# A change to a kernel

A Trainium2 kernel in raw Bass. Each change is traced through the code before it is run; then its result is given, and at the end why.

## The inputs

From the reference program:

~~~python
D_MODEL = 1024
BATCH = 1
SEQ = 512
DEPTH = 1
HG_HEADS = 8
HG_DK = 128
HG_DV = D_MODEL // HG_HEADS
HG_CHUNK = 64
RET_HEADS = 8
RET_DV = D_MODEL // RET_HEADS
RET_DK = RET_DV // 2
RET_CHUNK = 128
ROPE_BASE = 10000.0
EPS = 1e-6
HG_Q = HG_HEADS * HG_DK
HG_V = HG_HEADS * HG_DV
RET_Q = RET_HEADS * RET_DK
RET_V = RET_HEADS * RET_DV
SPLITS = [HG_Q, HG_Q, HG_V, HG_V, RET_Q, RET_Q, RET_V, RET_V, D_MODEL, D_MODEL]
D_IN = sum(SPLITS)
DEPTH_2 = 2
N_A_LAYERS = DEPTH_2 // 2
N_B_LAYERS = DEPTH_2 - N_A_LAYERS
CONV_WIDTH = 31
HEAD_DIM = 64
N_HEADS = D_MODEL // HEAD_DIM
N_KV_HEADS = N_HEADS // 4
GROUP = N_HEADS // N_KV_HEADS
WINDOW = 128
BLOCK = 128
N_BUCKETS = 32
MAX_DISTANCE = 128
D_FF = -(-8 * D_MODEL // (3 * 256)) * 256
NEG_INF = -1e30
_drawn_inputs = setup_inputs
def setup_inputs(seed=0):
    out = dict(first_inputs(seed))
    for name, value in second_inputs(seed + 1).items():
        if name != "x":
            out[name + "_2"] = value
    return out
def setup_inputs(seed=0):
    import zlib
    import numpy as np
    out = dict(_drawn_inputs(seed))
    spreads = {}
    factors = {'norm_g': 3.268,
     'b_ada': 3.12,
     'hg_lb_logits': 7.003,
     'hg_norm_g': 8.0,
     'ret_norm_g': 8.0,
     'conv_b_pw1_2': 3.627,
     'conv_ln_b_2': 3.868,
     'norm_kv_2': 4.274,
     'sinks_2': 8.0}
    for name, (base, spread) in spreads.items():
        noise = np.random.default_rng([zlib.crc32(name.encode()), seed]).standard_normal(out[name].shape)
        drawn = base * np.exp(spread * noise) if base else spread * noise
        out[name] = __import__('jax').numpy.asarray(drawn.astype(out[name].dtype))
    for name, factor in factors.items():
        out[name] = (out[name] * factor).astype(out[name].dtype)
    return out
~~~

## The kernel

This version passes the check below. Parts that the changes do not touch are left out, as marked.

~~~python
from contextlib import ExitStack
import numpy as np
import concourse.bass as bass
from concourse import mybir
F32 = mybir.dt.float32
F32R = mybir.dt.float32r
I32 = mybir.dt.int32
ACT = mybir.ActivationFunctionType
ALU = mybir.AluOpType
AX_X = mybir.AxisListType.X
P = 128
T = 512
# ... lines 13 to 26 left out
FF_PARTS = (8, 8, 6)
MIXED_PARTS = 2
def ff_order():
    order, starts = [], [sum(FF_PARTS[:part]) for part in range(len(FF_PARTS))]
    for part, n in enumerate(FF_PARTS):
# ... lines 32 to 35 left out
FF_ORDER, FF_STARTS = ff_order()
FF_PAIRS = len(FF_ORDER)
FF_MIXES = sum(FF_PARTS[:MIXED_PARTS]) // 2
HALF = KC // 2
TH = T // 2
PAIRED = tuple(c + h * HALF for c in range(HALF) for h in range(2))
# ... lines 42 to 62 left out
    done, bank, last, order, runs, n = {c: 0 for c in DVE_CHUNKS}, {}, {}, [], [], 0
# ... lines 64 to 85 left out
GROUP = P // FOLD
# ... lines 87 to 96 left out
    for layer in range(2):
# ... lines 98 to 121 left out
class Steps:
    def __init__(self, eng, sem):
        self.eng, self.sem = eng, sem
# ... lines 125 to 130 left out
    def mark(self, ins):
        ins.then_inc(self.sem, 1)
        self.local += 1
        return self.local
    def wait(self, local=None):
        v = self.base + (self.local if local is None else local)
        self.eng.wait_ge(self.sem, v if self.i is None else self.i * self.per + v)
    def done(self, ins):
        self.mark(ins)
        self.wait()
def program(nc, weights, ada_in, xT, x_turned, vec_in, sinks_in, rel_in, ret_tab, lvl_in, eye_in, tri_in, hot_in, ident_in, taps_in,
            rel_scratch, glu_scratch, outT):
    ctx = ExitStack()
    with ctx:
        def sb(name, shape, dt=F32, where=ctx):
            return where.enter_context(nc.sbuf_tensor(name, shape, dt))
        def sem(name):
            return ctx.enter_context(nc.semaphore(name))
# ... lines 149 to 172 left out
        sq = sb("sq", [P, 2, T])
        lnv = sb("lnv", [P, T])
        rstd = sb("rstd", [P, T])
        hbuf = sb("hbuf", [P, 4, T])
        sink = sb("sink", [P, AH])
        sink_neg = sb("sink_neg", [P, AH])
        first = ExitStack()
# ... lines 180 to 219 left out
        second = ExitStack()
# ... lines 221 to 226 left out
        res = sb("res", [P, KC, T], where=second)
# ... lines 228 to 268 left out
        gps = ctx.enter_context(nc.psum_tensor("gps", [P, SLOTS, T], F32))
        aps = ctx.enter_context(nc.psum_tensor("aps", [P, 4, T], F32))
# ... lines 271 to 276 left out
        evicted = [sem(f"evicted{j}") for j in range(SLOTS)]
# ... lines 278 to 292 left out
        made = sem("made")
# ... lines 294 to 371 left out
        block_high = sem("block_high")
        block_ready = sem("block_ready")
        mix_made = sem("mix_made")
        mix_high = sem("mix_high")
        mix_ready = sem("mix_ready")
        silu_ready = sem("silu_ready")
# ... lines 378 to 384 stand in the diff
        half_added = sem("half_added")
        y_ready = sem("y_ready")
        out_done = sem("out_done")
        def vcol(name, c=0):
            return vec[:, VEC[name] + c:VEC[name] + c + 1]
        def vdyn(name, c):
# ... lines 391 to 409 left out
        products = [hbuf[:, 0, :], hbuf[:, 1, :], hbuf[:, 2, :], sq[:, 0, :], sq[:, 1, :]]
# ... lines 411 to 420 left out
        FIRST_SQUARES = [sq[:, 0, :], sq[:, 1, :]] + [hbuf[:, n, :] for n in range(4)]
        HALVES = (slice(0, TH), slice(TH, T))
        LAST_ROWS = [(c, HALVES[0]) for c in range(KC - 2)] + [(c, slice(0, T)) for c in range(KC - 2, KC)] + [(c, HALVES[1]) for c in range(KC - 2)]
        LAST_BANKS = (gps[:, 3, 0:TH], gps[:, 0, TH:])
        X_MIX, X_CONV_IN, X_PW2, X_KV, X_Q = range(5)
        UP_SUM, UP_ROW, GATE_ROW = ((aps[:, 2, 0:TH], gps[:, 2, 0:TH]), (aps[:, 3, 0:TH], gps[:, 3, 0:TH]), (gps[:, 0, :], gps[:, 1, :]))
        UP_ROWS = (aps[:, 2:4, 0:TH], gps[:, 2:4, 0:TH])
        NORM_BANK = gps[:, 1, :]
        MIX_BANKS, BLOCK_BANKS = aps[:, 0:2, :], aps[:, 2:4, :]
        MIX_T2, MIX_T3, MIX_T1, MIX_T4 = (MIX_BANKS[:, n // 2, n % 2 * TH:(n % 2 + 1) * TH] for n in range(4))
        SQUARES = [sq[:, 0, :], sq[:, 1, :]] + [squares[:, n, :] for n in range(5)] + [hbuf[:, 0, :]]
        def staged(f):
            return gps[:, 0:2, :] if f % FF_PAIRS == 0 else aps[:, 0:2, :]
        def block_bank(c):
            return hbuf[:, 2, :] if c == KC - 2 else BLOCK_BANKS[:, c % 2, :]
        def halves(ap):
            return ap.rearrange("p (a t) -> p a t", a=2)
        def blocks_of(w, s, sums=None):
            a, b = w[:, 2 * s, :], w[:, 2 * s + 1, :]
            made = {} if sums is None else {f"sum{n}": sums[:, s, at, :] for at, n in enumerate((1, 2, 4))}
            return {"w11": a[:, 0:T], "w12": a[:, T:], "diff": b[:, 0:T], "w22": b[:, T:], **made}
        hidden_mix = (xa_mix, xb_mix)
        def hid_single(m):
            at = 3 * 4 * TH if m == 0 else 4 * TH + (m - 1) * 2 * TH
            return (hid_bottom if m == 0 else hid_top)[:, at:at + 2 * TH].rearrange("p (h t) -> p h t", h=2)
        def hid_double(m):
            at = m * 4 * TH if m < 3 else 0
            return (hid_bottom if m < 3 else hid_top)[:, at:at + 4 * TH].rearrange("p (b h t) -> p b h t", b=2, h=2)
        def hid_mix(layer, m, h):
            return hidden_mix[layer][:, :, m, h, :].rearrange("p (a b) t -> p a b t", a=2)
# ... lines 451 to 456 stand in the diff
        U_KEYS = 7
        U_SC = (8, 9)
        U_STATE = 10
        U_AV = ((11, 12), (22, 23))
        U_NORM = ((13, 14), (24, 25))
        USES = (7, 7, 6, 6)
        block = ctx.enter_context(nc.Block())
        @block.sync
        def _(sp):
# ... lines 466 to 512 left out
            def ffn(layer):
                f0, up, down = layer * FF_PAIRS, START[f"up{layer}"], START[f"down{layer}"]
                loads(up, up + 1)
                for m in range(FF_PAIRS // 2):
                    loads_behind_sums(up + 1 + m, f0 + 2 * m)
# ... lines 518 to 527 left out
        def _(pool):
            TT = nc.gpsimd.tensor_tensor
            for j in range(SLOTS):
                pool.sem_inc(lo_ready[j], 1)
            def w_low(I, j):
                pool.wait_ge(hi_ready[j], I + 1)
                TT(w_lo[:, j, :], w_raw[:, j, :], w_hi[:, j, :].bitcast(F32), ALU.subtract).then_inc(lo_ready[j], 1)
            for j in range(3):
                w_low(0, j)
            with pool.Fori(0, PAIRS) as p:
                def head_low(e, r):
                    pool.wait_ge(osq_high, p * 4 + (2 * e + r + 1))
                    TT(osq_lo[:, r, :], hbuf[:, 2 + r, :], osq_hi[:, r, :].bitcast(F32), ALU.subtract).then_inc(osq_low, 1)
# ... lines 541 to 548 left out
            TT(lead_lo, mixed[:, 0, :], lead_hi.bitcast(F32), ALU.subtract).then_inc(lead_ready, 1)
# ... lines 550 to 555 left out
            def tap(i):
# ... lines 557 to 560 left out
                if c == SHARED_CHUNK and k == SHARED_AT:
                    pool.wait_ge(conv_done, TAPS_END.index(c) + 1)
# ... lines 563 to 579 left out
            pool.wait_ge(conv_done, TAPS_END.index(DVE_CHUNKS[0]) + 1)
# ... lines 581 to 584 left out
            pool.sem_inc(diff_low, 1)
# ... lines 586 to 589 left out
            def pair_low(I, f, s):
                raw, hi, lo = blocks_of(w_raw, s), blocks_of(w_hi, s, sum_hi), blocks_of(w_lo, s, sum_lo)
                pool.wait_ge(hi_ready[2 * s], I + 1)
                TT(lo["w11"], raw["w11"], hi["w11"].bitcast(F32), ALU.subtract).then_inc(first_low, 1)
                pool.wait_ge(raw_in[2 * s + 1], I * 16 + 16)
                pool.wait_ge(diff_low, f + 1)
                TT(diff[:], raw["w11"], raw["diff"], ALU.subtract).then_inc(diff_made, 1)
                TT(lo["w12"], raw["w12"], hi["w12"].bitcast(F32), ALU.subtract).then_inc(lo_ready[2 * s], 1)
                pool.wait_ge(diff_high, f + 1)
                TT(lo["diff"], diff[:], hi["diff"].bitcast(F32), ALU.subtract).then_inc(diff_low, 1)
                pool.wait_ge(hi_ready[2 * s + 1], I + 1)
                TT(lo["w22"], raw["w22"], hi["w22"].bitcast(F32), ALU.subtract).then_inc(lo_ready[2 * s + 1], 1)
# ... lines 602 to 607 left out
            def hidden_mix_low(layer, part, m):
                pool.wait_ge(hid_mix_high, mixes_before(layer, part) + m + 1)
                TT(hid_mix(layer, m, 1), hid_rows, hid_mix(layer, m, 0).bitcast(F32), ALU.subtract).then_inc(hid_mix_low, 1)
            def ffn(layer):
                f0, up, down = layer * FF_PAIRS, START[f"up{layer}"], START[f"down{layer}"]
# ... lines 613 to 617 left out
                for n in range(2, FF_PAIRS):
                    pair_low(up + n // 2, f0 + n, n % 2)
                    kind, part, k = FF_ORDER[n - 2]
# ... lines 621 to 628 left out
        def _(act):
# ... lines 630 to 817 left out
            nc.scalar.activation(sq[:, 0, :], lnv[:], ACT.Exp, scale=-1.0).then_inc(rstd_ready, 1)
# ... lines 819 to 821 left out
            nc.scalar.activation(sq[:, 0, :], lnv[:], ACT.Exp, scale=-0.5).then_inc(second_ready, 1)
# ... lines 823 to 866 left out
            for c in range(KC):
                act.wait_ge(h_ready, KC + c + 1)
                nc.scalar.activation(xa_hi[:, c, :], hbuf[:, c % 4, :], ACT.Silu, bias=vcol("ln_b", c)).then_inc(xh_ready, 1)
                nc.scalar.activation(conv[:, c, :], hbuf[:, c % 4, :], ACT.Silu, bias=vcol("ln_b", c)).then_inc(silu_done, 1)
            raw, high = [blocks_of(w_raw, s) for s in range(2)], [blocks_of(w_hi, s, sum_hi) for s in range(2)]
            def first_row_high(I, s):
                act.wait_ge(raw_in[2 * s], I * 16 + 16)
                act.wait_ge(tile_done[2 * s], I + 1)
                nc.scalar.copy(w_hi[:, 2 * s, :], w_raw[:, 2 * s, :]).then_inc(hi_ready[2 * s], 1)
            def last_block_high(I, s):
                act.wait_ge(raw_in[2 * s + 1], I * 16 + 16)
                act.wait_ge(tile_done[2 * s + 1], I + 1)
                nc.scalar.copy(high[s]["w22"], raw[s]["w22"]).then_inc(hi_ready[2 * s + 1], 1)
            def sums_high(I, f, s):
                act.wait_ge(tile_done[2 * s + 1], I + 1)
                act.wait_ge(sum_made, 3 * f + 2)
                nc.scalar.copy(sum_hi[:, s, 0:2, :], staged(f)).then_inc(sum_high, 1)
            def last_sum_high(f, s):
                act.wait_ge(sum_made, 3 * f + 3)
                nc.scalar.copy(high[s]["sum4"], staged(f)[:, 0, :]).then_inc(sum_high, 1)
            def diff_to_high(I, f, s):
                act.wait_ge(diff_made, f + 1)
                act.wait_ge(tile_done[2 * s + 1], I + 1)
                nc.scalar.copy(high[s]["diff"], diff[:]).then_inc(diff_high, 1)
            def copied(f, step, dst, src):
                act.wait_ge(product_done, 4 * f + step)
                nc.scalar.copy(dst, src).then_inc(partial_copied, 1)
            def residual_mix(layer, phase, n, x_mix, first_ahead=0):
                gain = lambda c: vcol("norm_ffn", layer * KC + PAIRED[c])
                up, f0 = START[f"up{layer}"], layer * FF_PAIRS
                def scale(c):
# ... lines 898 to 903 left out
                    nc.scalar.mul(block_bank(c), res[:, PAIRED[c], :], gain(c)).then_inc(scaled, 1)
                def top_high(m):
                    nc.scalar.mul(x_blocks[:, 0, m, 0, :], res[:, PAIRED[2 * m], 0:TH], gain(2 * m)).then_inc(block_high, 1)
                def bottom_high(m):
                    nc.scalar.mul(x_blocks[:, 1:3, m, 0, :], halves(res[:, PAIRED[2 * m + 1], :]), gain(2 * m + 1)).then_inc(block_high, 1)
# ... lines 909 to 913 left out
                def mixes_high(m):
                    act.wait_ge(mix_made, HALF * layer + m + 1)
                    nc.scalar.copy(x_mix[:, :, m, 0, :], MIX_BANKS.rearrange("p a (b t) -> p (a b) t", t=TH)).then_inc(mix_high, 1)
                def square(c):
                    nc.scalar.activation(SQUARES[c], res[:, PAIRED[c], :], ACT.Square).then_inc(sq_ready, 1)
# ... lines 919 to 948 left out
                sums_high(up, f0, 0)
                last_block_high(up, 0)
                diff_to_high(up, f0, 0)
# ... lines 952 to 954 left out
                last_sum_high(f0, 0)
# ... lines 956 to 959 left out
                act.wait_ge(sum_low, 2 * f0 + 2)
                copied(f0, 1, GATE_ROW[0][:, 0:TH], UP_ROW[0])
                act.wait_ge(mix_made, HALF * layer + HALF)
                for n in range(2):
                    nc.scalar.copy(x_mix[:, 2 * n:2 * n + 2, HALF - 1, 0, :], halves(MIX_BANKS[:, n, :])).then_inc(mix_high, 1)
                square(7)
            residual_mix(0, "pw2", RMS_FF0, xb_mix, first_ahead=1)
            def ffn(layer, hidden, norm, n_next, gain=None, dst=None):
                f0, up, down = layer * FF_PAIRS, START[f"up{layer}"], START[f"down{layer}"]
# ... lines 969 to 986 stand in the diff
                    copied(f, 1, GATE_ROW[s][:, 0:TH], UP_ROW[s])
                for n in range(FF_PAIRS):
# ... lines 989 to 995 stand in the diff
                    else:
                        w_high(down, 0)
                    if kind == "up":
                        silu(up + (n - 1) // 2, 1 - s)
                    if n > 1:
                        first_copy(f, I, s)
# ... lines 1002 to 1009 stand in the diff
                        sums_high(I1, f + 1, s1)
                    if more:
                        last_block_high(I1, s1)
                        diff_to_high(I1, f + 1, s1)
                    else:
                        w_high(down, 1)
                    copied(f, 4, GATE_ROW[s][:, TH:], UP_ROW[s])
                    if more:
                        last_sum_high(f + 1, s1)
                    if n == 0:
                        rms_finish(norm, bank=NORM_BANK)
# ... lines 1021 to 1033 stand in the diff
                    band = bass.AP(rel_scratch.tensor, P - 1, [[REACH, P], [P * (REACH + 1), AH], [1, BAND]])
                    act.dma_start(bias[:], band).then_inc(bias_in, 16)
                residual(f"down{layer}", n_next, gain, dst, chunks=KC - layer)
            ffn(0, xa_hi, RMS_FF0, RMS_ATTN, lambda c: vcol("norm_kv", c), xb_hi)
            I = START["kv"]
            ahead(I, 0)
# ... lines 1040 to 1048 left out
            act.sem_inc(tile_done[2], 1)
            ahead(I, 3)
            for t in range(NT):
                ins = nc.scalar.mul(vtok[:, t, :], gps[:, 2 + t // 2, (t % 2) * 2 * P:(t % 2 + 1) * 2 * P], r_col[:, 1, t:t + 1])
                if t % 2:
                    ins.then_inc(evicted[2 + t // 2], 1)
            def probs_out(c):
                for e in range(2):
                    hh = 2 * c + e
                    act.wait_ge(pt_full, hh + 1)
                    nc.scalar.copy(pT[:, e, 0:4, :], aps[:, 2 * e, :].rearrange("p (n t) -> p n t", t=P))
                    nc.scalar.copy(pT[:, e, 4:7, :], aps[:, 2 * e + 1, 0:3 * P].rearrange("p (n t) -> p n t", t=P))\
                      .then_inc(pt_ready, 1)
            def attention_high(c):
                act.wait_ge(o_full, c + 1)
                nc.scalar.copy(xb_hi[:, c, :], gps[:, c % SLOTS, :]).then_inc(o_hi, 1)
# ... lines 1065 to 1087 left out
            for h, cols in enumerate(HALVES):
                act.wait_ge(half_added, h + 1)
                nc.scalar.activation(sq[:, 1, cols], res[:, KC - 1, cols], ACT.Square).then_inc(sq_ready, 1)
                act.wait_ge(sum_done, SUMS[RMS_LAST] + h)
                own.done(nc.scalar.activation(lnv[:, cols], aps[:, h, cols], ACT.Ln, bias=eps_col[:], scale=1.0 / D))
                nc.scalar.activation(rstd[:, cols], lnv[:, cols], ACT.Exp, scale=-0.5).then_inc(rstd_ready, 1)
        @block.vector
        def _(dve):
            own = Steps(dve, dve_own)
            TT, TS, STT = nc.vector.tensor_tensor, nc.vector.tensor_scalar, nc.vector.scalar_tensor_tensor
# ... lines 1098 to 1101 left out
            for j in range(SLOTS):
                dve.sem_inc(evicted[j], 1)
                dve.sem_inc(taken[j], 1)
            dve.sem_inc(gates_used, 1)
            dve.sem_inc(mixed_ready, 1)
            dve.sem_inc(rows_free, 2)
            def x_build(src, gain, hi, lo):
                dve.wait_ge(rstd_ready, RMS_LN + 1)
                def h(c):
                    STT(by_tile(hbuf[:, c % 4, :]), by_tile(src[:, c, :]), gain(c), rows_of, ALU.mult, ALU.mult).then_inc(h_ready, 1)
                for c in range(3):
                    h(c)
                for c in range(KC):
                    dve.wait_ge(silu_done, c + 1)
                    TT(lo[:, c, :], src[:, c, :], hi[:, c, :].bitcast(F32), ALU.subtract).then_inc(x_ready, 1)
                    if c + 3 < KC:
                        h(c + 3)
            def gain_low(b, c, gain, hi, lo):
                dve.wait_ge(xh_ready, KC * b + c + 1)
                STT(lo[:, c, :], res[:, c, :], gain(c), hi[:, c, :].bitcast(F32), ALU.mult, ALU.subtract).then_inc(x_ready, 1)
            own.done(nc.vector.memset(lnv[:, 0:P], 1.0))
            TT(ones_r[:], lnv[:, 0:P], lnv[:, 0:P], ALU.mult)
            nc.vector.memset(eps_col[:], EPS).then_inc(made, 1)
# ... lines 1125 to 1131 left out
            TT(lbt[:, 1, :], l1, lbt[:, 2, :], ALU.subtract).then_inc(lb_shift, 1)
# ... lines 1133 to 1152 left out
            def scaled_input(c):
# ... lines 1154 to 1158 left out
                own.wait(gain_at[c])
                STT(hbuf[:, c % 4, :], x0[:, c, :], mix_gain[:, c:c + 1], rstd[:], ALU.mult, ALU.mult).then_inc(h_ready, 1)
# ... lines 1161 to 1178 left out
            with dve.Fori(0, PAIRS) as p:
# ... lines 1180 to 1191 left out
                def exponents(e, inside=None):
# ... lines 1193 to 1198 left out
                    TT(hbuf[:, 0, :].rearrange("p (e a s) -> p e a s", e=2, a=2), view(x, P - 1, [[P + 1, 2], [P, 2], [0, P]]),
                       x.rearrange("p (e a s) -> p e a s", e=2, a=2), ALU.subtract).then_inc(exps_ready, 1)
# ... lines 1201 to 1218 left out
                def carried(u, dst, order, decay=None):
                    b = bank(u)
                    own.done(nc.vector.tensor_copy(dst[:, 0, :], b[:, order[0] * P:(order[0] + 1) * P]))
                    for n in (1, 2):
                        more = b[:, order[n] * P:(order[n] + 1) * P]
                        if decay is None:
                            ins = TT(dst[:, n, :], more, dst[:, n - 1, :], ALU.add)
                        else:
                            ins = STT(dst[:, n, :], dst[:, n - 1, :], decay[n - 1], more, ALU.mult, ALU.add)
# ... lines 1228 to 1232 left out
                def near_levels(e):
                    u = U_LV[e]
                    for n, levels in enumerate(LEVEL_BANKS):
                        b = bank(u + n)
                        dve.sem_inc(passed, 1)
                        for m, level in enumerate(levels):
                            ins = nc.vector.copy_predicated(right(at_near[:], level), close(lvl_mask[:, level, :], level),
# ... lines 1240 to 1374 left out
            def residual(phase, n, scale=None, shift=None, build=None, double=False):
                def add_squares(m):
# ... lines 1377 to 1379 left out
                    ins = TT(lnv[:], sq[:, 0, :] if m == 1 else lnv[:], sq[:, m % 2, :], ALU.add)
                    if double:
                        total = hbuf[:, 2, :]
                        ins = TT(total, hbuf[:, 0, :] if m == 1 else total, hbuf[:, m % 2, :], ALU.add)
# ... lines 1384 to 1389 left out
                for c in range(KC):
# ... lines 1391 to 1397 left out
                    if scale is not None:
                        ins = STT(res[:, c, :], b, scale(c), res[:, c, :], ALU.mult, ALU.add)
                    elif shift is not None:
                        ins = STT(res[:, c, :], b, shift(c), res[:, c, :], ALU.add, ALU.add)
                    else:
                        ins = TT(res[:, c, :], b, res[:, c, :], ALU.add)
# ... lines 1404 to 1416 left out
            TT(lnv[:], rstd[:], sq[:, 0, :], ALU.mult).then_inc(both_ready, 1)
            dve.wait_ge(sq_ready, KC * RMS_FIRST + KC)
            def normed_residual(c):
                STT(res[:, c, :], res[:, c, :], vcol("final_g", c), rstd[:], ALU.mult, ALU.mult).then_inc(res_ready, 1)
            made_at = {}
            def taps(plan):
                for c, k, b, last in plan:
# ... lines 1424 to 1430 left out
                    else:
                        own.wait(made_at[c])
# ... lines 1433 to 1442 left out
            def gate(c, I, j, scaled_at):
                dve.wait_ge(sig_ready, c + 1)
                own.wait(scaled_at)
# ... lines 1446 to 1456 left out
            dve.wait_ge(conv_done, TAPS_END.index(PART_CHUNK) + 1)
# ... lines 1458 to 1473 left out
            def two_sums(I, f, s):
# ... lines 1475 to 1480 left out
                TT(second_sum(f), first_sum(f), raw[s]["w11"], ALU.subtract).then_inc(sum_made, 1)
            def sums_low(f, s):
                dve.wait_ge(sum_high, 2 * f + 1)
                TT(sum_lo[:, s, 0:2, :], staged(f), sum_hi[:, s, 0:2, :].bitcast(F32), ALU.subtract).then_inc(sum_low, 1)
            def last_sum(f, s):
                dve.wait_ge(sum_low, 2 * f + 1)
                TT(first_sum(f), raw[s]["w12"], second_sum(f), ALU.subtract).then_inc(sum_made, 1)
            def last_sum_low(f, s):
                dve.wait_ge(sum_high, 2 * f + 2)
                TT(last_low[s], first_sum(f), last_high[s].bitcast(F32), ALU.subtract).then_inc(sum_low, 1)
            def residual_mix(layer, phase, n, x_mix, shift=None):
                up, f0 = START[f"up{layer}"], layer * FF_PAIRS
                gain = lambda c: vcol("norm_ffn", layer * KC + PAIRED[c])
                second = lambda c: res[:, PAIRED[c], TH:]
                first = lambda c: res[:, PAIRED[c], 0:TH]
                made = {}
                def evict(c):
                    I, j, chunk = START[phase] + c // SLOTS, c % SLOTS, PAIRED[c]
                    b = full(I, j)
                    if shift is not None:
                        ins = STT(res[:, chunk, :], b, shift(chunk), res[:, chunk, :], ALU.add, ALU.add)
                    else:
                        ins = TT(res[:, chunk, :], b, res[:, chunk, :], ALU.add)
                    ins.then_inc(evicted[j], 1)
                def evicted_before(c):
                    dve.wait_ge(evicted[c % SLOTS], START[phase] + c // SLOTS + 2)
                def top_low(m):
                    dve.wait_ge(block_high, KC * layer + 2 * m + 1)
                    TT(x_blocks[:, 0, m, 1, :], block_bank(2 * m)[:, 0:TH], x_blocks[:, 0, m, 0, :].bitcast(F32), ALU.subtract).then_inc(block_ready, 1)
                def bottom_low(m):
# ... lines 1511 to 1513 left out
                    if m < HALF - 1:
                        ins = TT(x_blocks[:, 1:3, m, 1, :], halves(block_bank(c)), high, ALU.subtract)
                    else:
                        ins = STT(x_blocks[:, 1:3, m, 1, :], halves(res[:, PAIRED[c], :]), gain(c), high, ALU.mult, ALU.subtract)
                    ins.then_inc(block_ready, 1)
                def first_mix(m):
# ... lines 1520 to 1524 left out
                    made[m] = own.mark(STT(MIX_T1, second(c), gain(c), block_bank(c)[:, 0:TH], ALU.mult, ALU.subtract))
                def mix(m):
                    c = 2 * m + 1
                    evicted_before(c)
                    own.wait(made[m])
                    at = own.mark(STT(MIX_T2, second(c), gain(c), MIX_T1, ALU.mult, ALU.subtract))
                    STT(MIX_T3, second(c), gain(c), block_bank(c - 1)[:, TH:], ALU.mult, ALU.subtract)
                    own.wait(at)
                    STT(MIX_T4, first(c), gain(c), MIX_T2, ALU.mult, ALU.subtract).then_inc(mix_made, 1)
                def mix_low(m, first=0, last=HALF, step=1):
                    dve.wait_ge(mix_high, (HALF + 1) * layer + m + step)
                    mixes = MIX_BANKS.rearrange("p a (b t) -> p (a b) t", t=TH)[:, first:last]
                    TT(x_mix[:, first:last, m, 1, :], mixes, x_mix[:, first:last, m, 0, :].bitcast(F32), ALU.subtract).then_inc(mix_ready, 1)
# ... lines 1538 to 1559 left out
                two_sums(up, f0, 0)
                bottom_low(2)
                mix_low(2)
                sums_low(f0, 0)
                last_sum(f0, 0)
# ... lines 1565 to 1567 left out
                last_sum_low(f0, 0)
# ... lines 1569 to 1574 left out
                two_sums(up, f0 + 1, 1)
            residual_mix(0, "pw2", RMS_FF0, xb_mix, shift=lambda c: vcol("b_pw2", c))
            def ffn(layer, hidden_hi, hidden_lo, norm, n_next, build=None):
                f0, up, down = layer * FF_PAIRS, START[f"up{layer}"], START[f"down{layer}"]
                def rows_taken(s):
                    if s == 1:
                        for j in (2, 3):
                            dve.sem_inc(evicted[j], 1)
                def gate_and_up(n, part, k):
                    f, I, s = f0 + n, up + n // 2, n % 2
                    if n == 0:
                        dve.wait_ge(rstd_ready, norm + 1)
                    dve.wait_ge(tile_done[2 * s + 1], I + 2)
                    TT(sq[:, s, :], GATE_ROW[s], rstd[:], ALU.mult).then_inc(evicted[s], 1)
                    own.done(TT(UP_ROWS[s], UP_ROWS[s], halves(hbuf[:, 2 * s + 1, :]), ALU.add))
# ... lines 1590 to 1637 stand in the diff
                        down_added(n - 1, k)
                    if n == 0:
                        dve.wait_ge(sq_used, USED[norm] + KC - 2)
# ... lines 1641 to 1657 stand in the diff
                gain_low(X_Q, c, lambda c: vcol("norm_mix", KC + c), xa_hi, xa_lo)
            dve.wait_ge(rstd_ready, RMS_ATTN + 1)
            for j in range(2):
                TT(kT[:, j, :], full(START["kv"], j), rstd[:], ALU.mult).then_inc(evicted[j], 1)
            TS(sink_neg[:], sink[:], -1.0, None, ALU.mult)
            dve.wait_ge(bias_in, 16)
            def queries(c):
                STT(qT[:, c % 2, :], full(START["q"] + c // SLOTS, c % SLOTS), -HD ** -0.5, rstd[:], ALU.mult, ALU.mult)\
# ... lines 1666 to 1686 left out
            def attention_low(c):
                dve.wait_ge(o_hi, c + 1)
                TT(xb_lo[:, c, :], gps[:, c % SLOTS, :], xb_hi[:, c, :].bitcast(F32), ALU.subtract).then_inc(o_lo, 1)
# ... lines 1690 to 1703 left out
            for n, (c, cols) in enumerate(LAST_ROWS):
# ... lines 1705 to 1707 left out
                STT(y[:, c, cols], res[:, c, cols], vcol("norm_final", c), rstd[:, cols], ALU.mult, ALU.mult).then_inc(y_ready, 1)
# ... lines 1709 to 1711 left out
        def _(pe):
            mm = nc.tensor.matmul
            for j in range(SLOTS):
                pe.sem_inc(tile_done[j], 1)
# ... lines 1716 to 1780 left out
            def sum_squares(n, c):
                pe.wait_ge(sq_ready, KC * n + c + 1)
                mm(aps[:, 0, :], ones[:], sq[:, c % 2, :], start=c == 0, stop=c == KC - 1).then_inc(sum_done, 1)
# ... lines 1784 to 1800 left out
            pe.wait_ge(made, 1)
# ... lines 1802 to 2009 left out
            def column_sums(out, src, first, last):
                for g in range(NT):
                    ins = mm(out[g * GROUP:(g + 1) * GROUP, 0:P], ones[:, 0:GROUP], src[:, g * P:(g + 1) * P], start=first, stop=last)
                return ins
            def to_rows(src):
                for g in range(NT):
                    rows = slice(g * GROUP, (g + 1) * GROUP)
                    ins = mm(aps[:, g, g * P:(g + 1) * P], fold[rows, :], src[rows, :], start=True, stop=True)
# ... lines 2018 to 2042 left out
            for c in TAPS_END:
                if c not in (DVE_CHUNKS[0], SHARED_CHUNK, PART_CHUNK):
                    pe.wait_ge(conv_done, TAPS_END.index(c) + 1)
# ... lines 2046 to 2052 left out
            for c in range(KC):
# ... lines 2054 to 2056 left out
                column_sums(gps[:, 0, :], sq[:, c % 2, :], c == 0, c == KC - 1).then_inc(sum_done, 1)
# ... lines 2058 to 2069 left out
            def hidden_inputs(layer):
                mix = hidden_mix[layer]
                return {"w11": lambda k, h: hid_single(k)[:, h, :], "w12": lambda k, h: hid_double(k)[:, 0, h, :],
                        "sum4": lambda k, h: hid_double(k)[:, 1, h, :], "sum1": lambda k, h: mix[:, 0, k, h, :],
                        "diff": lambda k, h: mix[:, 1, k, h, :], "w22": lambda k, h: mix[:, 2, k, h, :],
                        "sum2": lambda k, h: mix[:, 3, k, h, :]}
            def seven_products(f, I, s, x, lead=None):
                def input_made(name, k):
                    if name == "w11":
                        pe.wait_ge(block_ready, KC * lead + 2 * k + 1)
                    elif name in ("w12", "sum4"):
# ... lines 2081 to 2093 left out
                pe.wait_ge(rows_free, f + 1)
# ... lines 2095 to 2114 left out
                product("w12", GATE_ROW[s][:, 0:TH]).then_inc(tile_done[2 * s], 1)
# ... lines 2116 to 2121 left out
                product("sum4", GATE_ROW[s][:, TH:]).then_inc(tile_done[2 * s + 1], 1)
            def ffn(layer_n, norm, x_mix, hidden):
                f0, up, down = layer_n * FF_PAIRS, START[f"up{layer_n}"], START[f"down{layer_n}"]
                x, own_x = normed_inputs(x_mix), hidden_inputs(layer_n)
                def quads(first, last):
                    with pe.Fori(first, last) as i:
                        for s in range(2):
                            seven_products(i * 2 + (f0 + s), i + up, s, x)
                seven_products(f0, up, 0, x, lead=layer_n)
                pe.wait_ge(evicted[1], up + 1)
                sum_running(norm, bank=NORM_BANK, last_square=SQUARES[KC - 1])
                seven_products(f0 + 1, up, 1, x)
                at = 1
                for part in range(MIXED_PARTS):
                    lead_down, last_down = (FF_ORDER.index(("down", part, m)) for m in (0, KC // 2 - 1))
# ... lines 2137 to 2150 stand in the diff
                for c in range(2, KC - layer_n):
                    dense(down + c // SLOTS, c % SLOTS, hidden, n)
            ffn(0, RMS_FF0, xb_mix, xa)
            I = START["kv"]
            for j in range(2):
                dense(I, j, xb, operand=x_wait(X_KV) if j == 0 else None)
# ... lines 2157 to 2243 left out
            def sum_last(h):
                pe.wait_ge(sq_ready, KC * RMS_LAST + KC + h)
                mm(aps[:, h, HALVES[h]], ones[:], sq[:, 1, HALVES[h]], start=False, stop=True).then_inc(sum_done, 1)
# ... lines 2247 to 2287 left out
    for layer in range(2):
# ... lines 2289 to 2293 left out
        for kind, part, k in FF_ORDER:
# ... lines 2295 to 2353 left out
def kernel(**inputs):
# ... lines 2355 to 2378 left out
    aps = {k: nc.dram_tensor(f"{k}_dram", v.shape, mybir.dt.from_np(v.dtype), kind="ExternalInput").ap()
# ... lines 2380 to 2386 left out
~~~

## The check

Each version is built for the chip and then run in the instruction-level simulator with its race detector on. The run must end, and the outputs must be finite and agree with the reference within bounds. A version can fail by a data race, a semaphore race, a deadlock, NaN or inf, wrong values, a read of memory that it has not written, or a refusal by the build. The simulator fills memory that was never written with NaN and refuses most reads of bytes that still belong to an earlier tile.

## Change 1, to the kernel above

~~~diff
--- before.py
+++ after.py
@@ -378,7 +378,8 @@
         rows_free = sem("rows_free")
         hid_high = sem("hid_high")
         hid_low = sem("hid_low")
-        hid_mixed = sem("hid_mixed")
+        row_ready = sem("row_ready")
+        row_copied = sem("row_copied")
         hid_mix_high = sem("hid_mix_high")
         hid_mix_low = sem("hid_mix_low")
         half_done = sem("half_done")
@@ -451,6 +452,8 @@
         hid_rows = hbuf[:, 0:4:2, :].rearrange("p a (b t) -> p a b t", b=2)
         def hidden_at(layer, part, k):
             return layer * FF_CHUNKS + FF_STARTS[part] + k
+        def mixed_at(layer, part, k):
+            return layer * 2 * FF_MIXES + FF_STARTS[part] + k
         def mixes_before(layer, part):
             return layer * FF_MIXES + FF_STARTS[part] // 2
         U_LV = (0, 15)
@@ -969,18 +972,26 @@
                 def silu(I, s):
                     act.wait_ge(evicted[s], I + 2)
                     nc.scalar.activation(sq[:, s, :], sq[:, s, :], ACT.Silu).then_inc(silu_ready, 1)
-                def hidden_high(f, part, k):
-                    row = hbuf[:, 2 * (k % 2), :]
+                def row_copy(s, part, k):
+                    mixes = mixes_before(layer, part) + k // 2
+                    if mixes > 0:
+                        act.wait_ge(hid_mix_low, mixes)
+                    nc.scalar.copy(halves(hbuf[:, 0, :]), UP_ROWS[s]).then_inc(row_copied, 1)
+                def hidden_high(s, part, k):
+                    act.wait_ge(row_ready, hidden_at(layer, part, k) + 1)
+                    if part >= MIXED_PARTS:
+                        nc.scalar.copy(halves(hidden[:, k, :]), UP_ROWS[s]).then_inc(hid_high, 1)
+                    elif k % 2 == 1:
+                        nc.scalar.copy(hid_double(k // 2)[:, :, 0, :], UP_ROWS[s]).then_inc(hid_high, 1)
+                    elif part > 0 and k == 0:
+                        row_copy(s, part, k)
+                    else:
+                        nc.scalar.copy(hid_single(k // 2)[:, 0, :], UP_ROWS[s][:, 0, :]).then_inc(hid_high, 1)
+                        row_copy(s, part, k)
+                def early_high():
+                    nc.scalar.copy(hid_single(0)[:, 0, :], hbuf[:, 0, 0:TH]).then_inc(hid_high, 1)
+                def hidden_mix_high(f, part, m):
                     act.wait_ge(rows_free, f + 3)
-                    if part >= MIXED_PARTS:
-                        ins = nc.scalar.copy(hidden[:, k, :], row)
-                    elif k % 2 == 0:
-                        ins = nc.scalar.copy(hid_single(k // 2)[:, 0, :], row[:, 0:TH])
-                    else:
-                        ins = nc.scalar.copy(hid_double(k // 2)[:, :, 0, :], halves(row))
-                    ins.then_inc(hid_high, 1)
-                def hidden_mix_high(part, m):
-                    act.wait_ge(hid_mixed, mixes_before(layer, part) + m + 1)
                     nc.scalar.copy(hid_mix(layer, m, 0), hid_rows).then_inc(hid_mix_high, 1)
                 def first_copy(f, I, s):
                     act.wait_ge(evicted[s], I + 1)
@@ -989,7 +1000,6 @@
                     f, I, s = f0 + n, up + n // 2, n % 2
                     I1, s1 = up + (n + 1) // 2, (n + 1) % 2
                     kind, part, k = FF_ORDER[n - 1] if n else (None, None, None)
-                    early = kind == "up" and k == 0 and part > 0
                     more = n + 1 < FF_PAIRS
                     if more:
                         first_row_high(I1, s1)
@@ -1002,8 +1012,8 @@
                     if more and n > 0:
                         sums_high(I1, f + 1, s1)
                     copied(f, 2, hbuf[:, 2 * s + 1, TH:], UP_SUM[s])
-                    if kind == "up" and not early:
-                        hidden_high(f - 1, part, k)
+                    if kind == "up":
+                        hidden_high(1 - s, part, k)
                     copied(f, 3, hbuf[:, 2 * s + 1, 0:TH], UP_ROW[s])
                     if n == 0:
                         act.wait_ge(sq_used, USED[norm] + 4)
@@ -1021,13 +1031,14 @@
                         first_copy(f + 1, I1, s1)
                     if kind == "down" and k == KC // 2 - 1:
                         act.wait_ge(tile_done[2 * (1 - s) + 1], up + (n - 1) // 2 + 2)
-                        hidden_high(f0 + FF_ORDER.index(("up", part + 1, 0)), part + 1, 0)
+                        if part + 1 < MIXED_PARTS:
+                            early_high()
                     if kind == "up" and part < MIXED_PARTS and k % 2 == 1:
-                        hidden_mix_high(part, k // 2)
+                        hidden_mix_high(f - 1, part, k // 2)
                 kind, part, k = FF_ORDER[-1]
                 w_high(down, 2)
                 silu(I, s)
-                hidden_high(f, part, k)
+                hidden_high(s, part, k)
                 if layer == 0:
                     act.wait_ge(tile_done[3], down + 1)
                     act.wait_ge(rel_out, 16)
@@ -1590,48 +1601,58 @@
                     if part >= MIXED_PARTS:
                         own.done(TT(UP_ROWS[s], UP_ROWS[s], halves(rstd[:]), ALU.mult))
                     dve.wait_ge(silu_ready, hidden_at(layer, part, k) + 1)
-                    mixes = mixes_before(layer, min(part, MIXED_PARTS)) + (k // 2 if part < MIXED_PARTS else 0)
-                    if k % 2 == 0 and mixes > 0:
-                        dve.wait_ge(hid_mix_low, mixes)
-                    TT(halves(hbuf[:, 2 * s, :]), UP_ROWS[s], halves(sq[:, s, :]), ALU.mult).then_inc(rows_free, 1)
-                    rows_taken(s)
+                    TT(UP_ROWS[s], UP_ROWS[s], halves(sq[:, s, :]), ALU.mult).then_inc(row_ready, 1)
                 def down_added(n, m):
                     I, s = up + n // 2, n % 2
                     dve.wait_ge(tile_done[2 * s + 1], I + 2)
                     summed = own.mark(TT(UP_ROWS[s], UP_ROWS[s], halves(hbuf[:, 2 * s + 1, :]), ALU.add))
-                    first = own.mark(TT(sq[:, s, :], GATE_ROW[s], rstd[:], ALU.mult))
-                    dve.sem_inc(evicted[s], 1)
+                    first = own.mark(TT(GATE_ROW[s], GATE_ROW[s], rstd[:], ALU.mult))
                     own.wait(summed)
                     second = own.mark(TT(UP_ROWS[s], UP_ROWS[s], halves(rstd[:]), ALU.mult))
                     own.wait(first)
-                    TT(res[:, 2 * m, :], sq[:, s, :], res[:, 2 * m, :], ALU.add)
+                    TT(res[:, 2 * m, :], GATE_ROW[s], res[:, 2 * m, :], ALU.add).then_inc(evicted[s], 1)
                     own.wait(second)
                     TT(halves(res[:, 2 * m + 1, :]), UP_ROWS[s], halves(res[:, 2 * m + 1, :]), ALU.add).then_inc(rows_free, 1)
                     rows_taken(s)
                 made = {}
-                def hidden_low(part, k):
-                    even, odd = hbuf[:, 0, :], hbuf[:, 2, :]
-                    row, m = (even, odd)[k % 2], k // 2
-                    dve.wait_ge(hid_high, hidden_at(layer, part, k) + 1)
+                even, odd = hbuf[:, 0, :], hbuf[:, 2, :]
+                def high_at(part, k):
+                    return hidden_at(layer, part, k) + 1
+                def hidden_low(s, part, k):
+                    first, second = UP_ROWS[s][:, 0, :], UP_ROWS[s][:, 1, :]
                     if part >= MIXED_PARTS:
-                        TT(hidden_lo[:, k, :], row, hidden_hi[:, k, :].bitcast(F32), ALU.subtract).then_inc(hid_low, 1)
-                    elif k % 2 == 0:
-                        one = hid_single(m)
-                        TT(one[:, 1, :], row[:, 0:TH], one[:, 0, :].bitcast(F32), ALU.subtract).then_inc(hid_low, 1)
-                        dve.wait_ge(hid_low, hidden_at(layer, part, k) + 1)
-                        made["t1"] = own.mark(TT(even[:, 0:TH], even[:, TH:], even[:, 0:TH], ALU.subtract))
+                        dve.wait_ge(hid_high, high_at(part, k))
+                        TT(halves(hidden_lo[:, k, :]), UP_ROWS[s], halves(hidden_hi[:, k, :]).bitcast(F32), ALU.subtract).then_inc(rows_free, 1)
+                    elif k % 2 == 1:
+                        two = hid_double(k // 2)
+                        dve.wait_ge(hid_high, high_at(part, k))
+                        TT(two[:, :, 1, :], UP_ROWS[s], two[:, :, 0, :].bitcast(F32), ALU.subtract).then_inc(hid_low, 1)
+                        own.wait(made["t1"])
+                        third = own.mark(TT(odd[:, TH:], second, even[:, 0:TH], ALU.subtract))
+                        TT(even[:, TH:], second, even[:, TH:], ALU.subtract)
+                        own.wait(third)
+                        TT(odd[:, 0:TH], first, odd[:, TH:], ALU.subtract).then_inc(rows_free, 1)
+                    elif part > 0 and k == 0:
+                        dve.wait_ge(row_copied, mixes_before(layer, part) + 1)
+                        dve.sem_inc(rows_free, 1)
                     else:
-                        two = hid_double(m)
+                        one = hid_single(k // 2)
+                        dve.wait_ge(hid_high, high_at(part, k))
+                        TT(one[:, 1, :], first, one[:, 0, :].bitcast(F32), ALU.subtract).then_inc(hid_low, 1)
+                        dve.wait_ge(row_copied, mixes_before(layer, part) + k // 2 + 1)
+                        made["t1"] = own.mark(TT(even[:, 0:TH], second, even[:, 0:TH], ALU.subtract))
                         own.wait(made["t1"])
-                        own.mark(TT(even[:, TH:], odd[:, TH:], even[:, TH:], ALU.subtract))
-                        TT(two[:, :, 1, :], halves(row), two[:, :, 0, :].bitcast(F32), ALU.subtract).then_inc(hid_low, 1)
-                        dve.wait_ge(hid_low, hidden_at(layer, part, k) + 1)
-                        own.done(TT(odd[:, TH:], odd[:, TH:], even[:, 0:TH], ALU.subtract))
-                        TT(odd[:, 0:TH], odd[:, 0:TH], odd[:, TH:], ALU.subtract).then_inc(hid_mixed, 1)
+                        dve.sem_inc(rows_free, 1)
+                    rows_taken(s)
+                def early_low(part):
+                    one = hid_single(0)
+                    dve.wait_ge(hid_high, high_at(part, 0))
+                    TT(one[:, 1, :], even[:, 0:TH], one[:, 0, :].bitcast(F32), ALU.subtract).then_inc(hid_low, 1)
+                    dve.wait_ge(hid_low, mixed_at(layer, part, 0) + 1)
+                    made["t1"] = own.mark(TT(even[:, 0:TH], even[:, TH:], even[:, 0:TH], ALU.subtract))
                 for n in range(FF_PAIRS):
                     f, s = f0 + n, n % 2
                     kind, part, k = FF_ORDER[n - 1] if n else (None, None, None)
-                    early = kind == "up" and k == 0 and part > 0
                     if kind == "up":
                         gate_and_up(n - 1, part, k)
                     if kind == "down":
@@ -1641,17 +1662,18 @@
                     if n + 1 < FF_PAIRS:
                         sums_low(f + 1, 1 - s)
                         last_sum(f + 1, 1 - s)
-                    if kind == "up" and not early:
-                        hidden_low(part, k)
+                    if kind == "up":
+                        hidden_low(1 - s, part, k)
                     if n + 1 < FF_PAIRS:
                         last_sum_low(f + 1, 1 - s)
                     if n + 2 < FF_PAIRS:
                         two_sums(up + (n + 2) // 2, f + 2, s)
                     if kind == "down" and k == KC // 2 - 1:
-                        hidden_low(part + 1, 0)
+                        if part + 1 < MIXED_PARTS:
+                            early_low(part + 1)
                 kind, part, k = FF_ORDER[-1]
                 gate_and_up(FF_PAIRS - 1, part, k)
-                hidden_low(part, k)
+                hidden_low((FF_PAIRS - 1) % 2, part, k)
                 residual(f"down{layer}", n_next, build=build)
             ffn(0, xa_hi, xa_lo, RMS_FF0, RMS_ATTN, (X_KV, lambda c: vcol("norm_kv", c), xb_hi, xb_lo))
             for c in range(KC):
@@ -2137,14 +2159,14 @@
                     quads(at, lead_down // 2)
                     for n in range(lead_down // 2 * 2, last_down // 2 * 2 + 2):
                         if n == lead_down:
-                            pe.wait_ge(hid_low, hidden_at(layer_n, part + 1, 0))
+                            pe.wait_ge(hid_low, mixed_at(layer_n, part + 1, 0))
                             pe.wait_ge(hid_mix_low, mixes_before(layer_n, part + 1))
                         kind, _, _ = FF_ORDER[n]
                         seven_products(f0 + n, up + n // 2, n % 2, own_x if kind == "down" else x)
                     at = last_down // 2 + 1
                 quads(at, FF_PAIRS // 2)
                 n = FF_PARTS[-1]
-                ready_k = lambda k: pe.wait_ge(hid_low, hidden_at(layer_n, MIXED_PARTS, k) + 1)
+                ready_k = lambda k: pe.wait_ge(rows_free, f0 + FF_ORDER.index(("up", MIXED_PARTS, k)) + 3)
                 for k0, k1 in ((0, n - 1), (n - 1, n)):
                     for j in range(2):
                         dense(down, j, hidden, n, ready_k if j == 0 else None, part=(k0, k1))
~~~

### Trace

1. Hunks, in the diff's order.
 - Semaphores: `hid_mixed` goes; `row_ready` and `row_copied` come.
 - `mixed_at` is added, an index for `hid_low` that counts only the mixed parts.
 - ScalarE: `hidden_high` reads `UP_ROWS[s]` in PSUM instead of `hbuf`. `row_copy` copies `UP_ROWS[s]` to `hbuf[:, 0, :]`. `early_high` is new. `hidden_mix_high` waits on `rows_free`.
 - ScalarE loop: `early` is dropped, and `hidden_high(1 - s, part, k)` runs for every up. After the last down, only `part + 1 < MIXED_PARTS` calls `early_high`.
 - VectorE: `gate_and_up` leaves its product in `UP_ROWS`. `down_added` works in place in `GATE_ROW`. `hidden_low` is rewritten, `early_low` is new, and `rows_free` moves to the end of `hidden_low`.
 - TensorE: the `hid_low` thresholds use `mixed_at`, and part 2 waits on `rows_free`.

2. Counts of `hid_low`. Part 0 gives 8 increments. Part 1 gives one from `early_low` and seven from `hidden_low`. Part 2 gives none. A layer gives 16, and `FF_MIXES` is 8, so `layer * 2 * FF_MIXES` is 16 per layer. Before the first lead down the wait is `mixed_at(l, 1, 0)` = 8, before the second 16. `early_low` waits for 8 + 0 + 1 = 9, its own increment. These agree.

3. Counts of `hid_high`. Part 0 gives 8. For part 1 `k == 0` gives none in `hidden_high` and one in `early_high`, the ninth. Part 2 gives six. That is 22 a layer, as `hidden_at` needs. `row_copied` rises once per even k of parts 0 and 1, 8 a layer, and `mixes_before + k // 2 + 1` matches.

4. Counts of `rows_free`. The start is 2, and each pair adds one, in `hidden_low` or `down_added`. After pair f the value is f + 3. `hidden_mix_high(f - 1, ...)` waits for (f - 1) + 3, which the odd row's last subtraction supplies. The part 2 wait `f0 + index + 3` is met by the `hidden_lo` subtraction of that k. No cycle shows: ScalarE waits on `row_ready` before it copies, and VectorE raises it in `gate_and_up`, ahead of `hidden_low`.

5. Is any new operand illegal? `TT(GATE_ROW[s], GATE_ROW[s], rstd[:], ...)`, `TT(UP_ROWS[s], UP_ROWS[s], halves(sq[:, s, :]), ...)` and `TT(odd[:, TH:], second, even[:, 0:TH], ...)` each have one PSUM input and one SBUF input. PSUM writes are fp32. GpSimd still reads `hid_rows` in `hbuf`. Legal.

6. `hbuf` reuse. For k = 2, `row_copy` overwrites `hbuf[:, 0, :]`. It waits for `hid_mix_low` >= 1, so GpSimd has finished reading mix 0. VectorE's write of `odd` at k = 3 follows its wait for `row_copied` of k = 2, which carries the same order. In `early_high` the source was written by the earlier `row_copy` on ScalarE, VectorE had waited for that copy before it raised `rows_free`, and ScalarE's wait for `tile_done` of the last down, which TensorE raises behind its wait on `rows_free`, brings that order back to ScalarE. Closed.

7. In `down_added`, `evicted[s]` now rises on completion of the `res` addition that reads `GATE_ROW[s]`, after `own.wait(first)`. That is tighter than before.

8. Are the two engines kept apart in the PSUM banks of `UP_ROWS`? Trip n = 1, part 0, k = 0, s = 0: `UP_ROWS[0]` is `aps[:, 2:4, 0:TH]`, two banks.
 ScalarE issues `nc.scalar.copy(hid_single(0)[:, 0, :], UP_ROWS[0][:, 0, :]).then_inc(hid_high, 1)`, then `row_copy`. With `mixes` = 0 there is no wait, and it issues `nc.scalar.copy(halves(hbuf[:, 0, :]), UP_ROWS[s])`, which reads both banks.
 VectorE does `dve.wait_ge(hid_high, high_at(part, k))`, threshold 1, and issues `TT(one[:, 1, :], first, ...)`, with `first` = `UP_ROWS[0][:, 0, :]`, bank `aps[:, 2]`. Its wait on `row_copied` comes only after that subtraction.
 So ScalarE's second copy and VectorE's subtraction both start at the first copy's completion, with nothing between them, in one bank and all its quadrants. The Trainium skill's PSUM page says that two engines in one bank and quadrant at once collide, reads against reads included, with the error raised and wrong data read. The collision recurs at k = 2, 4, 6, alternating with s.

9. Does other changed code avoid this? For odd k ScalarE makes one copy from `UP_ROWS` and VectorE waits for it. ScalarE's next `copied(f, 3, ...)` reads `UP_ROW[s]` of the other s, other banks. Only the even rows with two copies are exposed.

10. Part 2, k = 0: where does the new early write land? The old code deferred this row until after the last down of part 1: it skipped it as `early`, then waited for `tile_done` of that down. The old order also shows that ("up", 2, 0) stands before that down, since otherwise the deferred call would have waited on a row that VectorE had not yet reached. The body of `ff_order` is left out, but this deadlock argument fixes the point.
 Now `hidden_high` for part 2 runs at once: `nc.scalar.copy(halves(hidden[:, 0, :]), UP_ROWS[s])`, with `hidden` = `xa_hi` in layer 0. No wait on the downs of part 1 guards it; `row_ready` follows only the up pair. VectorE also writes `hidden_lo[:, 0, :]` early.
 The downs of part 1 read `hidden_mix[0]` = `xa_mix`. Is that the same memory?

11. The allocation of `xa_mix` is left out. Sizes: `xa_mix` is 4 x 4 x 2 x 256 floats, 32 KiB, exactly `xa_hi` plus `xa_lo`. Allocated during those downs are, among others: weights 48 KiB, sums 24, the two mixes 64, `x_blocks` 24, the `hid_single`/`hid_double` areas 24, `res` 16, and `hbuf`, `sq`, `lnv`, `rstd` 16. That is 216 KiB of 224, if none of these share space. A separate 32 KiB for `xa_hi` and `xa_lo` does not fit beside them. So `xa_hi[:, 0, :]` very probably lies in a buffer that the remaining downs still read. In that case the early write is an unordered write against TensorE reads, a second data race. This rests on unseen lines; step 8 does not.

12. Weighing. Semaphore counts, operand forms and `hbuf` reuse close. Two accesses do not. The first met is at pair 0 of layer 0: `row_copy` and the low subtraction in one PSUM bank with no order. The second is the write of `hidden[:, 0, :]` ahead of the part 1 downs, likely over `xa_mix`. Both are of the same kind, so the forecast is a report of a data race or bank conflict.

Verdict before the run: it fails with a data race (chance of passing: 13 in 100).

### Result

The version failed with a data race.

~~~text
PsumBankConflict: PSUM bank conflict (core 0): DVE READ(aps) and the earlier Activation READ(aps) both use PSUM bank 6, partitions 0-31, and nothing orders them: the earlier instruction is Activation instruction #518 and engine DVE is only synchronized with Activation instructions through #517.
Prior Instruction I-2384 : ACT TensorCopy out=[dt.float32@hbuf_set:[[2048, 128], [1, 512]]] in=[dt.float32@aps_set+1024:[[2048, 128], [512, 2], [1, 256]]]  update:S[row_copied]++1
Current Instruction I-5530 : DVE TensorTensor wait:S[hid_high]>=1 out=[dt.float32r@hid_bottom_set+3328:[[3584, 128], [1, 256]]] in=[dt.float32@aps_set+1024:[[2048, 128], [1, 256]], dt.float32@hid_bottom_set+3072:[[3584, 128], [1, 256]]] op=AluOpType.subtract  update:S[hid_low]++1
~~~

## Trying a fix

Step 8 found it: #518 is `row_copy`, and `hid_high` >= 1 orders DVE only through #517, so bank 6 is read twice. `row_copied` must precede the subtraction. Steps 10 and 11's likely overwrite is mended too, by keeping row ("up", 2, 0) in `hbuf` until the downs end.

~~~diff
--- before.py
+++ after.py
@@ -980,5 +980,5 @@
                 def hidden_high(s, part, k):
                     act.wait_ge(row_ready, hidden_at(layer, part, k) + 1)
-                    if part >= MIXED_PARTS:
+                    if part >= MIXED_PARTS and k > 0:
                         nc.scalar.copy(halves(hidden[:, k, :]), UP_ROWS[s]).then_inc(hid_high, 1)
                     elif k % 2 == 1:
@@ -989,6 +989,9 @@
                         nc.scalar.copy(hid_single(k // 2)[:, 0, :], UP_ROWS[s][:, 0, :]).then_inc(hid_high, 1)
                         row_copy(s, part, k)
-                def early_high():
-                    nc.scalar.copy(hid_single(0)[:, 0, :], hbuf[:, 0, 0:TH]).then_inc(hid_high, 1)
+                def early_high(part):
+                    if part >= MIXED_PARTS:
+                        nc.scalar.copy(hidden[:, 0, :], hbuf[:, 0, :]).then_inc(hid_high, 1)
+                    else:
+                        nc.scalar.copy(hid_single(0)[:, 0, :], hbuf[:, 0, 0:TH]).then_inc(hid_high, 1)
                 def hidden_mix_high(f, part, m):
                     act.wait_ge(rows_free, f + 3)
@@ -1032,6 +1035,5 @@
                     if kind == "down" and k == KC // 2 - 1:
                         act.wait_ge(tile_done[2 * (1 - s) + 1], up + (n - 1) // 2 + 2)
-                        if part + 1 < MIXED_PARTS:
-                            early_high()
+                        early_high(part + 1)
                     if kind == "up" and part < MIXED_PARTS and k % 2 == 1:
                         hidden_mix_high(f - 1, part, k // 2)
@@ -1621,5 +1623,5 @@
                 def hidden_low(s, part, k):
                     first, second = UP_ROWS[s][:, 0, :], UP_ROWS[s][:, 1, :]
-                    if part >= MIXED_PARTS:
+                    if part >= MIXED_PARTS and k > 0:
                         dve.wait_ge(hid_high, high_at(part, k))
                         TT(halves(hidden_lo[:, k, :]), UP_ROWS[s], halves(hidden_hi[:, k, :]).bitcast(F32), ALU.subtract).then_inc(rows_free, 1)
@@ -1634,11 +1636,11 @@
                         TT(odd[:, 0:TH], first, odd[:, TH:], ALU.subtract).then_inc(rows_free, 1)
                     elif part > 0 and k == 0:
-                        dve.wait_ge(row_copied, mixes_before(layer, part) + 1)
+                        dve.wait_ge(row_copied, mixes_before(layer, part) + layer + 1)
                         dve.sem_inc(rows_free, 1)
                     else:
                         one = hid_single(k // 2)
                         dve.wait_ge(hid_high, high_at(part, k))
+                        dve.wait_ge(row_copied, mixes_before(layer, part) + layer + k // 2 + 1)
                         TT(one[:, 1, :], first, one[:, 0, :].bitcast(F32), ALU.subtract).then_inc(hid_low, 1)
-                        dve.wait_ge(row_copied, mixes_before(layer, part) + k // 2 + 1)
                         made["t1"] = own.mark(TT(even[:, 0:TH], second, even[:, 0:TH], ALU.subtract))
                         own.wait(made["t1"])
@@ -1648,4 +1650,7 @@
                     one = hid_single(0)
                     dve.wait_ge(hid_high, high_at(part, 0))
+                    if part >= MIXED_PARTS:
+                        TT(hidden_lo[:, 0, :], even, hidden_hi[:, 0, :].bitcast(F32), ALU.subtract)
+                        return
                     TT(one[:, 1, :], even[:, 0:TH], one[:, 0, :].bitcast(F32), ALU.subtract).then_inc(hid_low, 1)
                     dve.wait_ge(hid_low, mixed_at(layer, part, 0) + 1)
@@ -1670,6 +1675,5 @@
                         two_sums(up + (n + 2) // 2, f + 2, s)
                     if kind == "down" and k == KC // 2 - 1:
-                        if part + 1 < MIXED_PARTS:
-                            early_low(part + 1)
+                        early_low(part + 1)
                 kind, part, k = FF_ORDER[-1]
                 gate_and_up(FF_PAIRS - 1, part, k)
@@ -2167,5 +2171,5 @@
                 quads(at, FF_PAIRS // 2)
                 n = FF_PARTS[-1]
-                ready_k = lambda k: pe.wait_ge(rows_free, f0 + FF_ORDER.index(("up", MIXED_PARTS, k)) + 3)
+                ready_k = lambda k: pe.wait_ge(rows_free, f0 + FF_ORDER.index(("up", MIXED_PARTS, max(k, 1))) + 3)
                 for k0, k1 in ((0, n - 1), (n - 1, n)):
                     for j in range(2):
~~~

`row_copied` now orders both ScalarE reads before VectorE's. The parked row adds one `row_copied` a layer, nine in all, hence `+ layer`; `hid_high` stays 22. Its low part precedes row k = 1's `rows_free` increment, which TensorE now awaits for k = 0. The parked row waits for every mix, as part 1's does. Left-out pool lines and unseen aliasing could still hide a deadlock or race, but the counts close. Chance of passing: 77 in 100.

The patched version passed the check.

The run confirms that the patched version passes the whole check; it was not run on a chip. The moved `row_copied` wait cures the conflict and gives up the overlap of VectorE's low subtraction with `row_copy`. Issuing `row_copy` ahead of the copy that raises `hid_high` is another place to mend. The parking hunks guess at left-out allocations and `ff_order`; no run tested them alone, so neither the second race nor their need is proven.

## Why change 1 failed

The deciding rule is on the Trainium skill's PSUM page: ScalarE and VectorE may not access one bank and quadrant at the same time, two reads included, so an order must stand between them. Before the change ScalarE took this row from `hbuf`, in SBUF, and that kept the two apart. By the same page an overlap on a chip raises `PSUM_COLLISION` and colliding reads mostly return wrong data, so it is harmful there (not run).

The trace in hindsight. Step 8 decided it, naming both instructions, the bank and the missing wait. Its aside "alternating with s" is likely false: if part 0's ups come in order, k = 2, 4, 6 are all s = 0; the body of `ff_order` is left out. Step 2's "`mixed_at(l, 1, 0)` = 8" holds for layer 0; layer 1 gives 24. Step 11's "216 KiB of 224" adds up. Steps 10 and 11 rest on left-out lines and a guess; neither run settles that second race. The patched version lacks that early write, because it keeps part 2's first row in `hbuf` and calls `early_high(part + 1)` after the wait for the last down's `tile_done`.

To carry over. When a copy's source moves from SBUF to PSUM and the engine makes two copies of it, check that each access of another engine to the same bank and quadrant is ordered, before or after, against each of the copies and not only against the first, since two reads of one bank and quadrant also collide when they overlap.
